# A change to a kernel

A Trainium2 kernel in Tile. Each change is traced through the code before it is run; then its result is given, and at the end why.

## The reference

~~~python
import numpy as np
def setup_inputs():
    batch = 256
    channels = 256
    length = 4096
    return {
        "x": np.random.randn(batch, channels, length).astype(np.float32),
        "eps": np.float32(1e-5),
    }
def reference(x: np.ndarray, eps: np.float32) -> np.ndarray:
    mean = np.mean(x, axis=2, keepdims=True)
    var = np.var(x, axis=2, keepdims=True)
    return ((x - mean) / np.sqrt(var + eps)).astype(np.float32)
import numpy as _np_drawn
_drawn = setup_inputs
def setup_inputs():
    _np_drawn.random.seed(60284312)
    return _drawn()
~~~

## The kernel

This version passes the check below.

~~~python
from contextlib import ExitStack
import concourse.bass as bass
import concourse.tile as tile
from concourse import bass_utils, mybir
from concourse._compat import with_exitstack
@with_exitstack
def kernel_body(
    ctx: ExitStack,
    tc: tile.TileContext,
    x: bass.AP,
    eps: bass.AP,
    out: bass.AP,
):
    nc = tc.nc
    fp32 = mybir.dt.float32
    AX = mybir.AxisListType
    AF = mybir.ActivationFunctionType
    ALU = mybir.AluOpType
    P = 128
    K = 4
    BUFS = 3
    C = 64
    x_flat = x.flatten_outer_dims()
    out_flat = out.flatten_outer_dims()
    n, d = x_flat.shape
    assert n % (P * K) == 0 and d % C == 0
    ntiles = n // (P * K)
    x_t = x_flat.rearrange("(t p k) d -> t p k d", p=P, k=K)
    out_t = out_flat.rearrange("(t p k) d -> t p k d", p=P, k=K)
    assert ntiles == 128
    half = K // 2
    pool = ctx.enter_context(tc.tile_pool(name="pool", bufs=1))
    psum = ctx.enter_context(tc.tile_pool(name="psum", bufs=1, space=bass.MemoryType.PSUM))
    eps_tile = pool.tile([P, 1], fp32)
    junk = psum.tile([P, d], fp32)
    X = [pool.tile([P, K, d], fp32, name=f"x{s}") for s in range(BUFS)]
    part = [pool.tile([P, K, C], fp32, name=f"part{s}") for s in range(BUFS)]
    nsum, nmean, ss, std, rstd, nbias = (
        [pool.tile([P, K], fp32, name=f"{name}{s}") for s in range(BUFS)]
        for name in ("nsum", "nmean", "ss", "std", "rstd", "nbias")
    )
    loaded = [nc.alloc_semaphore(f"loaded{s}") for s in range(BUFS + 1)]
    stored = [nc.alloc_semaphore(f"stored{s}") for s in range(BUFS + 1)]
    own_v = nc.alloc_semaphore("own_v")
    own_a = nc.alloc_semaphore("own_a")
    means = nc.alloc_semaphore("means")
    stds = nc.alloc_semaphore("stds")
    scaled = nc.alloc_semaphore("scaled")
    done = [nc.alloc_semaphore(f"done{s}") for s in range(BUFS + 1)]
    ready = nc.alloc_semaphore("ready")
    def take(engine, sem, count):
        engine.wait_ge(sem, count)
        engine.sem_clear(sem)
    V, A, S = nc.vector, nc.scalar, nc.sync
    def vector_tile(s, r0=0, k=K, ld=None, dn=None):
        x = X[s]
        ld = loaded[s] if ld is None else ld
        dn = done[s] if dn is None else dn
        own = 0
        def mine(instruction):
            nonlocal own
            own += 1
            return instruction.then_inc(own_v, 1)
        if ld:
            take(V, ld, 16)
        for r in range(r0, r0 + k):
            c = slice(r, r + 1)
            row = x[:, r, :].rearrange("p (c f) -> p c f", c=C)
            mine(V.tensor_reduce(out=part[s][:, r, :], in_=row, axis=AX.X, op=ALU.add))
            V.wait_ge(own_v, own)
            mine(V.tensor_reduce(out=nsum[s][:, c], in_=part[s][:, r, :], axis=AX.X, op=ALU.add, negate=True))
            V.wait_ge(own_v, own)
            V.tensor_scalar_mul(out=nmean[s][:, c], in0=nsum[s][:, c], scalar1=1.0 / d).then_inc(means, 1)
        last = r0 + k - 1
        for i, c in enumerate((slice(r0, last), slice(last, last + 1))):
            if i == 0:
                V.wait_ge(stds, 1)
            else:
                take(V, stds, 2)
            mine(V.reciprocal(out=rstd[s][:, c], in_=std[s][:, c]))
            V.wait_ge(own_v, own)
            mine(V.tensor_mul(out=nbias[s][:, c], in0=nmean[s][:, c], in1=rstd[s][:, c]))
            if i == 0:
                V.wait_ge(own_v, own)
                V.sem_inc(scaled, 1)
            else:
                take(V, own_v, own)
            for r in range(r0, last - 1) if i == 0 else (last,):
                c = slice(r, r + 1)
                V.tensor_scalar(
                    out=x[:, r, :], in0=x[:, r, :], scalar1=rstd[s][:, c], scalar2=nbias[s][:, c],
                    op0=ALU.mult, op1=ALU.add,
                ).then_inc(dn, 1)
    def scalar_tile(s, r0=0, k=K, ld=None, dn=None):
        x = X[s]
        dn = done[s] if dn is None else dn
        last = r0 + k - 1
        for r in range(r0, r0 + k):
            c = slice(r, r + 1)
            if r == last:
                A.wait_ge(own_a, k - 1)
                A.activation(
                    out=std[s][:, r0:last], in_=ss[s][:, r0:last], func=AF.Sqrt, bias=eps_tile, scale=1.0 / d
                ).then_inc(stds, 1)
                take(A, means, k)
            else:
                if r > r0:
                    A.wait_ge(own_a, r - r0)
                A.wait_ge(means, r - r0 + 1)
            A.activation(
                out=junk, in_=x[:, r, :], func=AF.Square, bias=nmean[s][:, c], scale=1.0, accum_out=ss[s][:, c]
            ).then_inc(own_a, 1)
        take(A, own_a, k)
        c = slice(last, last + 1)
        A.activation(out=std[s][:, c], in_=ss[s][:, c], func=AF.Sqrt, bias=eps_tile, scale=1.0 / d).then_inc(stds, 1)
        c = slice(last - 1, last)
        take(A, scaled, 1)
        A.activation(
            out=x[:, last - 1, :], in_=x[:, last - 1, :], func=AF.Identity, bias=nbias[s][:, c], scale=rstd[s][:, c]
        ).then_inc(dn, 1)
    def rows_of(ap, t):
        if isinstance(t, int):
            return ap[t]
        first, period, count, i = t
        ap = ap[first : first + period * (count - 1) + 1 : period]
        return ap[bass.ds(i, 1)].rearrange("o p k d -> p (o k) d")
    def store(s, t):
        take(S, done[s], K)
        S.dma_start(out=rows_of(out_t, t), in_=X[s][:, :, :]).then_inc(stored[s], 16)
    def load(s, t, wait=True):
        if wait:
            take(S, stored[s], 16)
        S.dma_start(out=X[s][:, :, :], in_=rows_of(x_t, t)).then_inc(loaded[s], 16)
    def half_of(h):
        return slice(h * half, (h + 1) * half)
    def second(sems, s, h):
        return sems[BUFS] if h else sems[s]
    def store_half(s, t, h):
        r = half_of(h)
        take(S, second(done, s, h), half)
        S.dma_start(out=out_t[t][:, r, :], in_=X[s][:, r, :]).then_inc(second(stored, s, h), 16)
    def halves(tile_fn, s, first):
        for h in range(2):
            ld = second(loaded, s, h) if first or h == 0 else False
            tile_fn(s, h * half, half, ld, second(done, s, h))
    last = ntiles - 1
    rounds = (ntiles - 5) // BUFS
    L0 = 2
    with tc.tile_critical():
        with nc.Block() as block:
            @block.sync
            def _(sync):
                for h in range(2):
                    r = half_of(h)
                    S.dma_start(out=X[0][:, r, :], in_=x_t[0][:, r, :]).then_inc(second(loaded, 0, h), 16)
                load(1, 1, wait=False)
                store_half(0, 0, 0)
                store_half(0, 0, 1)
                load(2, 2, wait=False)
                store(1, 1)
                take(S, stored[BUFS], 16)
                load(0, 3)
                with S.Fori(0, rounds) as i:
                    for t in range(L0, L0 + BUFS):
                        store(t % BUFS, (t, BUFS, rounds, i))
                        load((t + 2) % BUFS, (t + 2, BUFS, rounds, i))
                load(last % BUFS, last)
                store((last - 2) % BUFS, last - 2)
                store((last - 1) % BUFS, last - 1)
                store_half(last % BUFS, last, 0)
                store_half(last % BUFS, last, 1)
                for s in ((last - 2) % BUFS, (last - 1) % BUFS, last % BUFS, BUFS):
                    take(S, stored[s], 16)
            @block.vector
            def _(vector):
                V.memset(eps_tile, eps).then_inc(ready, 1)
                halves(vector_tile, 0, True)
                vector_tile(1)
                with V.Fori(0, rounds) as i:
                    for j in range(BUFS):
                        vector_tile((L0 + j) % BUFS)
                vector_tile((last - 2) % BUFS)
                vector_tile((last - 1) % BUFS)
                halves(vector_tile, last % BUFS, False)
            @block.scalar
            def _(scalar):
                take(A, ready, 1)
                halves(scalar_tile, 0, True)
                scalar_tile(1)
                with A.Fori(0, rounds) as i:
                    for j in range(BUFS):
                        scalar_tile((L0 + j) % BUFS)
                scalar_tile((last - 2) % BUFS)
                scalar_tile((last - 1) % BUFS)
                halves(scalar_tile, last % BUFS, False)
_INS = ['x', 'eps']
_OUTS = [((256, 256, 4096), 'float32')]
_NUMBERS = {'eps': 9.999999747378752e-06}
def kernel(**inputs):
    import numpy as _np
    import concourse.bacc as _bacc
    import concourse.tile as _tile
    from concourse import mybir as _mybir
    from concourse.bass_utils import run_bass_kernel_spmd as _run
    nc = _bacc.Bacc("TRN2", target_bir_lowering=False, num_devices=1)
    arrays, args = {}, []
    for name in _INS:
        if name in _NUMBERS:
            args.append(_NUMBERS[name])
            continue
        a = _np.ascontiguousarray(inputs[name])
        if a.dtype.kind in "iu":
            a = a.astype(_np.int64)
        arrays[f"in_{name}_dram"] = a
        args.append(nc.dram_tensor(f"in_{name}_dram", a.shape, _mybir.dt.from_np(a.dtype), kind="ExternalInput").ap())
    for i, (shape, dtype) in enumerate(_OUTS):
        dt = _mybir.dt.from_np(_np.dtype(dtype))
        args.append(nc.dram_tensor(f"out_{i}_dram", shape, dt, kind="ExternalOutput").ap())
    with _tile.TileContext(nc) as tc:
        kernel_body(tc, *args)
    r = _run(nc, [arrays], core_ids=[0])
    got = tuple(r.results[0][f"out_{i}_dram"] for i in range(len(_OUTS)))
    return got[0]
~~~

## The check

Each version is built for the chip and then run in the instruction-level simulator with its race detector on. The run must end, and the outputs must be finite and agree with the reference within bounds. A version can fail by a data race, a semaphore race, a deadlock, NaN or inf, wrong values, a read of memory that it has not written, or a refusal by the build. The simulator fills memory that was never written with NaN and refuses most reads of bytes that still belong to an earlier tile. Tile gives a tile its slot at its first write; tiles of one tag take their slots in the order in which the code first writes them, while other ready work may be reordered; a deadlock over slots is found when the kernel is built. The race detector takes semaphore waits and drains, with what follows from them, as order. Queue order serves between TensorE's matmuls and transposes, except in the row-tile case below; on another engine it does not order a compute instruction's write after an earlier compute instruction's read, whatever the distance. It also counts as data races, when nothing orders them, two engines on one PSUM bank and 32-partition quadrant, reads included; two matmuls from different row tiles of one tiling mode into one bank and quadrant; and two Pool instructions in which different Q7 cores both read or both write the same 16 partitions, the cores being counted from each operand's start partition. A wait on an engine's compute instruction covers its earlier compute instructions. Most reads of SBUF or PSUM bytes last written under another tensor's name are refused, padding included.

## Change 1, to the kernel above

~~~diff
--- before.py
+++ after.py
@@ -51,7 +51,7 @@
     def take(engine, sem, count):
         engine.wait_ge(sem, count)
         engine.sem_clear(sem)
-    V, A, S = nc.vector, nc.scalar, nc.sync
+    V, A, S = nc.vector, nc.scalar, nc.gpsimd
     def vector_tile(s, r0=0, k=K, ld=None, dn=None):
         x = X[s]
         ld = loaded[s] if ld is None else ld
@@ -148,8 +148,8 @@
     L0 = 2
     with tc.tile_critical():
         with nc.Block() as block:
-            @block.sync
-            def _(sync):
+            @block.gpsimd
+            def _(gpsimd):
                 for h in range(2):
                     r = half_of(h)
                     S.dma_start(out=X[0][:, r, :], in_=x_t[0][:, r, :]).then_inc(second(loaded, 0, h), 16)
~~~

### Trace

1. Hunk one rebinds `S` from `nc.sync` to `nc.gpsimd`. Every `S.dma_start`, `take(S, ...)` and `S.Fori` moves to the Pool queue. Touched: `X[0..2]`, `loaded[0..3]`, `stored[0..3]`, `done[0..3]`. Hunk two changes `@block.sync` to `@block.gpsimd`, so the same program is emitted in the Pool engine's block. No shape, index, count or tag alters.

2. Is any `S` call left in a block of another engine? `S` occurs in `store`, `load`, `store_half` and the changed block. `vector_tile` uses `V`, `scalar_tile` uses `A`. The stream stays whole on one engine, and no other instruction runs on gpsimd. `V.memset` stays on Vector.

3. Is each transfer legal from Pool? All are fp32 to fp32 plain copies between DRAM and SBUF, without transpose. The Trainium skill's DMA page lets GpSimd issue direct copies; only the plain transpose is reserved for HWDGE. PSUM is touched only by `junk`, written by ScalarE. `wait_ge`, `sem_clear` and `Fori` are sequencer operations that the Vector and Scalar blocks also use. The dynamic row `ap[bass.ds(i, 1)]` is a DRAM offset from the loop register; `S.Fori` creates that register on Pool and the consuming `dma_start` is also on Pool, so register and user agree.

4. Do increments match? Each DMA has `.then_inc(..., 16)`. The same page says SWDGE posts 16 across engines for any shape, so `take(V, ld, 16)` and `take(S, stored[s], 16)` are met exactly once per transfer. Semaphores stay one per slot, so no two DMAs in flight share one.

5. First trips. Load halves of `X[0]` into `loaded[0]` and `loaded[3]`, then load 1. `store_half(0,0,0)` takes `done[0]` at 2; `store_half(0,0,1)` takes `done[3]` at 2. Each half on the compute side makes 2 increments: Vector on its row `last`, Scalar on row `last-1` (the range `r0..last-1` is empty for k=2). Then load 2, `store(1,1)` taking `done[1]` at 4: Vector rows 0, 1, 3 and Scalar row 2. `take(S, stored[3], 16)`, then `load(0,3)` takes `stored[0]`. Both half stores have landed before slot 0 is rewritten.

6. Middle. `rounds = 123 // 3 = 41`. For t=2: `store(2, ...)`, then `load(1, 4)` waits `stored[1]`, from tile 1. t=3: store slot 0, load slot 2 with tile 5, waiting on tile 2's store. t=4: store slot 1, load slot 0 with tile 6. At i=40 the stores are 122, 123, 124 and the loads 124, 125, 126. Bounds: t=4, load first=6, end 6+120+1=127, within 128.

7. End. `load(1, 127)` takes `stored[1]` from tile 124. Stores: 125 slot 2, 126 slot 0, then halves of 127 from slot 1 through `done[1]` and `done[3]`. Final takes cover `stored[2]`, `stored[0]`, `stored[1]`, `stored[3]`. Vector consumes tiles 0, 1, 2..124, 125, 126, 127, matching. The final tile's second half skips its load wait, yet its data came with the first.

8. Does a clear race with an increment under the new issuer? `done[s]` is cleared by Pool before its store; new increments need the next load, issued after `stored[s]`. `loaded[s]` is cleared by Vector before `done[s]` grows, so the next load follows through `done` and `stored`. The chain is all semaphores, none of it resting on the Sync queue.

9. Is Pool descriptor generation a hazard? The Trainium skill's SBUF page warns that Vector ops in 2-port mode lock GpSimd out of the shared port, and fp32 `tensor_scalar` may run so. That stalls until the Vector instruction ends; Vector waits for `loaded` outside any instruction, so no cycle follows. The Q7 core rule concerns Pool compute, of which none exists.

10. Ring capacity: the hang page warns of too many descriptors for the 16 KiB carveout. A `[128, 4, 4096]` tile is 64 KiB contiguous per partition on the DRAM side and on the SBUF side. That is 128 rows, perhaps a few elements each, spread over 16 engines, far from a many-short-runs pattern. Half loads have 32 KiB runs. Space: the X tiles take 192 KiB, parts 3 KiB, and 19 small tiles. If each is padded to 128 B, that is 2,432 B: 196,608 + 3,072 + 2,432 = 202,112 bytes, against about 208 KiB with the carveout already deducted.

11. Forecast: no fault stands. The riskiest access is the Pool-issued reload of a slot in the loop, closed by `take(S, stored[s], 16)`. A small doubt remains about software descriptors with a register offset.

Verdict before the run: it passes the check (chance of passing: 85 in 100).

### Result

The version deadlocked.

~~~text
DeadlockException: Deadlock detected!
simulate(): machine quiescent with 7 timeline(s) still parked — deadlock:
  The program has branches, so an instruction said to be still to come may never run.
  Core 0: PL is stuck at I-126 (DMACopy, kernel.py:133): it waits for descriptor-ring space: Sem103 is 0 and must be >= 16.
  Core 0: PE is stuck at I-681 (EventSemaphore): barrier_Pool_Activation_PE_DVE_SP_release (Sem97) is 0 and must be >= 1. PL I-688 (EventSemaphore) would add 4, but comes 25 instructions after I-126, where PL is stuck; 2 more instructions would add to it.
  Core 0: SP is stuck at I-685 (EventSemaphore): barrier_Pool_Activation_PE_DVE_SP_release (Sem97) is 0 and must be >= 1. PL I-688 (EventSemaphore) would add 4, but comes 25 instructions after I-126, where PL is stuck; 2 more instructions would add to it.
  Core 0: DVE is stuck at I-257 (ISA, kernel.py:53): loaded2 (Sem102) is 0 and must be >= 16. PL I-126 (DMACopy, kernel.py:133) adds 16 on each pass of its loop, and PL is stuck in that loop at I-126.
  Core 0: ACT is stuck at I-553 (Activation, kernel.py:110): means (Sem110) is 0 and must be >= 1. DVE I-262 (TensorScalarPtr, kernel.py:73) adds 1 on each pass of its loop, and DVE is stuck in that loop at I-257; 23 more instructions would add to it.
~~~

## Why change 1 failed

Another version passed the same check. Against the failing version (the hunks that bear on the fault; 5 others are left out):

~~~diff
--- before.py
+++ after.py
@@ -51,7 +50,7 @@
     def take(engine, sem, count):
         engine.wait_ge(sem, count)
         engine.sem_clear(sem)
-    V, A, S = nc.vector, nc.scalar, nc.gpsimd
+    V, A, S = nc.vector, nc.scalar, nc.sync
     def vector_tile(s, r0=0, k=K, ld=None, dn=None):
         x = X[s]
         ld = loaded[s] if ld is None else ld
@@ -148,32 +156,35 @@
     L0 = 2
     with tc.tile_critical():
         with nc.Block() as block:
-            @block.gpsimd
-            def _(gpsimd):
+            @block.sync
+            def _(sync):
                 for h in range(2):
                     r = half_of(h)
                     S.dma_start(out=X[0][:, r, :], in_=x_t[0][:, r, :]).then_inc(second(loaded, 0, h), 16)
                 load(1, 1, wait=False)
+                load(2, 2, wait=False)
                 store_half(0, 0, 0)
                 store_half(0, 0, 1)
-                load(2, 2, wait=False)
                 store(1, 1)
                 take(S, stored[BUFS], 16)
                 load(0, 3)
-                with S.Fori(0, rounds) as i:
-                    for t in range(L0, L0 + BUFS):
-                        store(t % BUFS, (t, BUFS, rounds, i))
-                        load((t + 2) % BUFS, (t + 2, BUFS, rounds, i))
-                load(last % BUFS, last)
-                store((last - 2) % BUFS, last - 2)
-                store((last - 1) % BUFS, last - 1)
+                load(1, 4)
+                with S.Fori(0, 20) as i:
+                    for j in range(L0, L0 + 6, 2):
+                        for t in (j, j + 1):
+                            store(t % BUFS, (t, 6, 20, i))
+                        for t in (j + 3, j + 4):
+                            load(t % BUFS, (t, 6, 20, i))
+                for op, t in ((store, 122), (store, 123), (load, 125), (store, 124), (load, 126), (load, 127),
+                              (store, 125), (store, 126)):
+                    op(t % BUFS, t)
                 store_half(last % BUFS, last, 0)
                 store_half(last % BUFS, last, 1)
                 for s in ((last - 2) % BUFS, (last - 1) % BUFS, last % BUFS, BUFS):
                     take(S, stored[s], 16)
             @block.vector
             def _(vector):
-                V.memset(eps_tile, eps).then_inc(ready, 1)
+                V.memset(eps_tile, eps / d**2).then_inc(ready, 1)
                 halves(vector_tile, 0, True)
                 vector_tile(1)
                 with V.Fori(0, rounds) as i:
~~~

The message reports that Pool, at I-126, "waits for descriptor-ring space: Sem103 is 0 and must be >= 16". I-126 is the `S.dma_start` in `load` that feeds `loaded2`, inside the loop.

The printed ids identify Sem103. `loaded2` is Sem102 and `means` is Sem110, and the allocation order is `loaded[0..3]`, `stored[0..3]`, `own_v`, `own_a`, `means`. Sem103 is therefore `loaded[3]`, which only the second half-load of tile 0 increments.

Vector consumes that count in `take(V, ld, 16)`, whose `engine.sem_clear(sem)` returns it to 0. This precedes `done[3]`, hence `store_half(0, 0, 1)`, and so precedes the loop. No later DMA raises `loaded[3]`, so the ring wait cannot be met. The message names no trip. Vector then starves on `loaded2`, Scalar on `means`, and PE and SP on the barrier.

The deciding rule comes from the message: ring space is recognised by an older DMA's completion semaphore. The two printed hunks return `S` to `nc.sync` and `@block.sync`. This cures it, since the Trainium skill's DMA page says HWDGE has no SBUF descriptor ring. The clears remain there harmlessly.

Whether a chip would hang is unclear (not run). The hang page warns of overflow on the Pool queue.

The trace in hindsight. Step 10 reached the right resource and closed it wrongly: "128 rows, perhaps a few elements each, spread over 16 engines, far from a many-short-runs pattern". It guessed a descriptor count for one transfer and never asked how space used by earlier transfers is returned. Eleven DMAs precede the first I-126.

Step 4 said the counts are "met exactly once per transfer", and step 8 tested clears only against the printed waits. Both assumed that nothing else observes a DMA's completion semaphore. The message shows a further wait, for ring space. Step 11 named the Pool-issued reload, the very instruction where Pool stuck, but called it "closed by `take(S, stored[s], 16)`"; that wait orders the bytes of the slot and does not raise `loaded[3]`, so "no fault stands" was false.

The printed code held the decisive facts. `sem_clear` follows every `wait_ge` in `take`, and `second(loaded, 0, 1)` is incremented once in the whole program. The DMA page also says that SWDGE keeps its rings in an SBUF carveout, which is new with `nc.gpsimd`. The slot and loop numbers in steps 5 to 7 and the space sum hold.

To carry over. When DMAs move from the Sync queue to the Pool queue, check the descriptor ring over all transfers, and whether the kernel clears a completion semaphore that a later ring-space wait may need, above all one that is incremented only once.
